# A change to a kernel

A Trainium2 kernel in raw Bass. Each change is traced through the code before it is run; then its result is given, and at the end why.

## The inputs

From the reference program:

~~~python
D_MODEL = 1024
BATCH = 1
SEQ = 512
DEPTH = 2
DEC_BATCH = 1
DEC_SEQ = 32
PAST_LEN = 512
CHUNK = 64
Q_BLOCK = 128
HEAD_DIM = 64
FOX_HEADS = 8
DIFF_HEADS = 4
RWKV_HEADS = 8
FOX_W = FOX_HEADS * HEAD_DIM
DIFF_W = DIFF_HEADS * 2 * HEAD_DIM
RWKV_W = RWKV_HEADS * HEAD_DIM
BRANCH_W = 512
N_BRANCH = 3
DECAY_LORA = 64
AAA_LORA = 64
GATE_LORA = 128
RWKV_IN = 3 * RWKV_W + DECAY_LORA + AAA_LORA + GATE_LORA
ROT_DIM = HEAD_DIM // 4
ROPE_THETA = 500000.0
N_MEM = 256
XATTN_HEADS = 4
XATTN_HEAD_DIM = 128
XATTN_W = XATTN_HEADS * XATTN_HEAD_DIM
FFN_HIDDEN = -(-8 * D_MODEL // (3 * 256)) * 256
IN_SPLITS = (FOX_W, FOX_W, FOX_W, FOX_HEADS, DIFF_W, DIFF_W, DIFF_W, RWKV_IN, N_BRANCH * D_MODEL)
IN_WIDTH = sum(IN_SPLITS)
RWKV_SPLITS = (RWKV_W, RWKV_W, RWKV_W, DECAY_LORA, AAA_LORA, GATE_LORA)
FORGET_BIAS_MEAN = 2.0
RMS_EPS = 1e-6
RWKV_GN_EPS = 64e-5
kernel_name = 'hybrid_fox_diff_rwkv7_stream_step'
~~~

The reference program's inputs, by name, type and shape:

~~~text
x_prompt: float32 [1, 512, 1024]
x_sample: float32 [1, 32, 1024]
mem_prompt: float32 [1, 256, 1024]
cache_fox_k: float32 [2, 1, 512, 8, 64]
cache_fox_v: float32 [2, 1, 512, 8, 64]
cache_fox_logf: float32 [2, 1, 512, 8]
cache_diff_k: float32 [2, 1, 512, 4, 2, 64]
cache_diff_v: float32 [2, 1, 512, 4, 128]
state_rwkv: float32 [2, 1, 8, 64, 64]
state_rwkv_shift: float32 [2, 1, 1792]
cache_mem_k: float32 [2, 1, 256, 4, 128]
cache_mem_v: float32 [2, 1, 256, 4, 128]
norm_mix_pre: float32 [2, 1024]
norm_mix_post: float32 [2, 1024]
w_in: float32 [2, 1024, 7944]
fox_forget_bias: float32 [2, 8]
diff_lambda: float32 [2, 4, 64]
diff_subln: float32 [2, 128]
rwkv_mu: float32 [2, 1792]
rwkv_w0: float32 [2, 512]
rwkv_w2: float32 [2, 64, 512]
rwkv_a0: float32 [2, 512]
rwkv_a2: float32 [2, 64, 512]
rwkv_g2: float32 [2, 128, 512]
rwkv_kk_scale: float32 [2, 512]
rwkv_ka: float32 [2, 512]
rwkv_rk: float32 [2, 8, 64]
rwkv_ln_gain: float32 [2, 512]
rwkv_ln_bias: float32 [2, 512]
w_branch: float32 [2, 3, 512, 1024]
w_out: float32 [2, 1024, 1024]
norm_x_pre: float32 [2, 1024]
norm_x_post: float32 [2, 1024]
norm_mem: float32 [2, 1024]
w_xq: float32 [2, 1024, 512]
w_xkv: float32 [2, 1024, 1024]
w_xo: float32 [2, 512, 1024]
norm_ffn_pre: float32 [2, 1024]
norm_ffn_post: float32 [2, 1024]
w_ffn_in: float32 [2, 1024, 5632]
w_ffn_out: float32 [2, 2816, 1024]
~~~

## The kernel

This version passes the check below. Parts that the changes do not touch are left out, as marked.

~~~python
from contextlib import ExitStack
import math
import numpy as np
import concourse.bass as bass
from concourse import mybir
F32 = mybir.dt.float32
BF16 = mybir.dt.bfloat16
F32R = mybir.dt.float32r
ACT = mybir.ActivationFunctionType
ALU = mybir.AluOpType
AX = mybir.AxisListType
ds = bass.ds
D_MODEL, SEQ, DEPTH, DEC_SEQ, PAST = 1024, 512, 2, 32, 512
CHUNK, HEAD_DIM, FOX_HEADS, DIFF_HEADS, RWKV_HEADS = 64, 64, 8, 4, 8
# ... lines 15 to 19 left out
P = 128
T = SEQ + DEC_SEQ
HT = T // 2
KM = D_MODEL // P
# ... lines 24 to 30 left out
V_LATE, V_GATE, V_BR, V_OUT, V_FFI, V_FFO = 13, 39, 63, 87, 95, 139
# ... lines 32 to 34 left out
CASTS = 19 + 24
FORGET_AT = 2
IN_ORDER = (0, 4, None, 8, 1, 5, 9, 2, 6, 10, 3, 7, 11)
# ... lines 38 to 44 stand in the diff
    if V_BR <= v < V_OUT:
        return 4
    return FFO_SPLIT[(v - V_FFO) % 3] if v >= V_FFO else 8
N_IN, N_BR, N_OUT, N_MEMKV, N_XQ, N_XO, N_FFI, N_FFO = 13, 24, 8, 8, 4, 8, 44, 8
G_IN = 0
G_BR = G_IN + N_IN
G_OUT = G_BR + N_BR
G_MEM = G_OUT + N_OUT
G_XQ = G_MEM + N_MEMKV
G_XO = G_XQ + N_XQ
G_FFI = G_XO + N_XO
G_FFO = G_FFI + N_FFI
TILES = G_FFO + N_FFO
# ... lines 58 to 77 left out
NVEC = _n
# ... lines 79 to 84 left out
GROUP = 32
DIFF_TILES = (4, 0, 1, 2, 3)
RW_LOADS = 10
def constants():
# ... lines 89 to 112 left out
    half = 8
# ... lines 114 to 122 left out
def build_program(nc, A, C_const, C_rope, O):
# ... lines 124 to 128 left out
    with ExitStack() as ctx:
        def sb(name, shape, dt=F32):
            return ctx.enter_context(nc.sbuf_tensor(name, shape, dt))
# ... lines 132 to 135 left out
        def sem(name):
            return ctx.enter_context(nc.semaphore(name))
        xT = sb("xT", [P, KM, T])
        hT, hTR = twins("hT", [P, KM, T])
        ring = sb("ring", [P, RING, 8, P])
        WHI = sb("WHI", [P, 2, 8, P], F32R)
        WLO = sb("WLO", [P, 2, 8, P], F32R)
        brT, brTR = twins("brT", [P, 12, T])
        CB = sb("CB", [P, NCONST])
        identb = sb("identb", [P, P], BF16)
        mfoxb = sb("mfoxb", [P, P], BF16)
        mdiffb = sb("mdiffb", [P, P], BF16)
        ones = sb("ones", [P, P])
# ... lines 149 to 156 stand in the diff
        U, UR = twins("U", [P, NU])
        PS = ctx.enter_context(nc.psum_tensor("PS", [P, 8, 512], F32))
        def const(name):
            return CB[:, _c[name][0]:_c[name][1]]
        def vec(name, i):
            return VT[:, _v[name] + i:_v[name] + i + 1]
# ... lines 163 to 172 left out
        def carver(start=0):
            at = [start]
            def carve(*dims, of=U):
                n = int(np.prod(dims))
                v = of[:, at[0]:at[0] + n]
                at[0] += n
                assert at[0] <= NU, at[0]
                if len(dims) == 1:
                    return v
                names = " ".join("abc"[:len(dims)])
                return v.rearrange(f"p ({names}) -> p {names}", **{"abc"[i]: d for i, d in enumerate(dims)})
            return carve
        cv = carver(0)
        SQ, RS = cv(KM, T), cv(T)
        xtok = cv(5, D_MODEL)
        FOX_BUF = 2 * T + 2 * (T + PAST) + 2 * T + 2 * (4 + 9 + 5) * HEAD_DIM
        cv = carver(FOX_BUF)
        EST = cv(4, T)
# ... lines 191 to 195 left out
        TZ = cv(2, T)
        ONES = cv(SEQ)
        PAST_IN = FOX_BUF + 5 * T + 3 * (T + PAST) + 40 + 2 * T + SEQ
        HH = carver(NU - KM * T)(KM, T, of=UR)
        cv = carver(0)
        FQ, FK, FVR, FPK, FVT, FKT = ([], [], [], [], [], [])
        for _ in range(2):
# ... lines 203 to 205 left out
            FPK.append(cv(2, 4, HEAD_DIM))
            FVT.append(cv(2, 9, HEAD_DIM))
            FKT.append(cv(2, 5, HEAD_DIM))
# ... lines 209 to 214 stand in the diff
        DTMP, DST = cv(T), cv(3, 8)
        DQ, DK, DVR, DPK, DVT, DKT = ([], [], [], [], [], [])
        for h in range(2):
            if h == 1:
                cv = carver(FOX_BUF)
# ... lines 220 to 225 left out
        cv = carver(FOX_BUF + 2 * T + PAST + T + (4 + 9 + 5) * P)
# ... lines 227 to 234 left out
        cv = carver(0)
# ... lines 236 to 238 left out
        BE, KH = cv(9, CHUNK), cv(9, CHUNK)
# ... lines 240 to 244 left out
        PL = [[cv(3, CHUNK) for _ in range(12)] for _ in range(3)]
# ... lines 246 to 248 left out
        GST = cv(2, 2, HT)
# ... lines 250 to 254 left out
        cv = carver(KM * T + T)
        YT, YL = cv(KM, T), carver(KM * T + T)(KM, T, of=UR)
        mtok = carver(2 * KM * T + T)(2, D_MODEL)
        GS = cv(4, T)
# ... lines 259 to 263 left out
        cv = carver(KM * T + T)
# ... lines 265 to 270 left out
        XST = cv(3, 4)
        cv = carver(0)
        GH, GL = cv(KF, T, of=UR), cv(KF, T, of=UR)
# ... lines 274 to 286 stand in the diff
        split_done, part_used, x_split = sem("split_done"), sem("part_used"), sem("x_split")
        tile_done, tile_freed_act, tile_freed_dve = sem("tile_done"), sem("tile_freed_act"), sem("tile_freed_dve")
        bar = sem("phase_ended")
        vec_loaded, vec_turned, vec_ready = sem("vec_loaded"), sem("vec_turned"), sem("vec_ready")
        sq_act, sq_dve, sums_done, rstd_ready, h_ready = (
            sem(n) for n in ("sq_act", "sq_dve", "sums_done", "rstd_ready", "h_ready"))
        est_stored, est_free = [sem(f"est_stored{i}") for i in range(4)], sem("est_free")
        fx_free, df_free = ([sem(f"{n}_free{h}") for h in range(2)] for n in ("fx", "df"))
        rw_free = sem("rw_free")
        xs_free = sem("xs_free")
        rw_gate_loaded = sem("rw_gate_loaded")
        lf_step, lf_turned, lf_put, lf_stored, dc_ready = (
            sem(n) for n in ("lf_step", "lf_turned", "lf_put", "lf_stored", "dc_ready"))
        plf_loaded = sem("plf_loaded")
        fx_loaded = [[sem(f"fx_loaded{b}{h}") for h in range(2)] for b in range(2)]
        fx_stored = [sem("fx_stored0"), sem("fx_stored1")]
        fx_scaled, fx_scores, fx_max, fx_exp, fx_norm, fx_turned, fx_put, fx_out, fx_evac = (
            sem("fx_" + n) for n in ("scaled", "scores", "max", "exp", "norm", "turned", "put", "out", "evac"))
        rope_loaded = sem("rope_loaded")
        df_loaded = [sem("df_loaded0"), sem("df_loaded1")]
        df_stored = [sem("df_stored0"), sem("df_stored1")]
        (df_rot, df_rotated, df_scores, df_max, df_exp, df_comb, df_turned, df_put, df_out, df_sq, df_sum, df_rs,
         df_evac) = (sem("df_" + n) for n in ("rot", "rotated", "scores", "max", "exp", "comb", "turned", "put",
                                             "out", "sq", "sum", "rs", "evac"))
        lo_loaded, lo_mixed, lo_act, lo_done, lo_evac_act, lo_evac_dve, lo_stored = (
            sem("lo_" + n) for n in ("loaded", "mixed", "act", "done", "evac_act", "evac_dve", "stored"))
        (rw_loaded, rw_in, rw_sum, rw_clip, rw_exps, rw_chain, rw_state, rw_final, rw_fin, rw_stored) = (
            sem("rw_" + n) for n in ("loaded", "in", "sum", "clip", "exps", "chain", "state", "final", "fin",
                                     "stored"))
        rp_y, rp_mean, rp_yc, rp_sq, rp_var, rp_rs, rp_done = (
            sem("rp_" + n) for n in ("y", "mean", "yc", "sq", "var", "rs", "done"))
        rw_mm, rw_ev, rw_eva = ([sem(f"rw_{n}{g}") for g in range(3)] for n in ("mm", "ev", "eva"))
        xa_loaded, xa_stored, xa_scores, xa_max, xa_exp, xa_norm, xa_turned, xa_put, xa_out, xa_evac = (
            sem("xa_" + n) for n in ("loaded", "stored", "scores", "max", "exp", "norm", "turned", "put", "out",
                                     "evac"))
        end_turned, end_put, end_stored, end_put2 = (
            sem("end_" + n) for n in ("turned", "put", "stored", "put2"))
        fx_rows, shift_stored, lo_w_loaded = (
            sem(n) for n in ("fx_rows", "shift_stored", "lo_w_loaded"))
        lam_step, x_updated = sem("lam_step"), sem("x_updated")
        y_ready, g_ready = sem("y_ready"), sem("g_ready")
        gt_done, gt_evac, gt_cast, gt_free = sem("gt_done"), sem("gt_evac"), sem("gt_cast"), sem("gt_free")
        gt_stored = [sem("gt_stored0"), sem("gt_stored1")]
        gs_loaded, gs_ready, gs_free = [sem(f"gs_loaded{i}") for i in range(4)], sem("gs_ready"), sem("gs_free")
        late_done, late_evac, late_free = sem("late_done"), sem("late_evac"), sem("late_free")
        late_stored = [sem(f"late_stored{i}") for i in range(4)]
        sums_put = sem("sums_put")
        NBAR = 3
        def phase_end(eng, l, k):
            eng.drain().then_inc(bar, 1)
            eng.wait_ge(bar, (l * NBAR + k + 1) * 4)
        def half(t, h):
            return t[:, h * HT:(h + 1) * HT]
# ... lines 340 to 343 left out
        def _(sp):
# ... lines 345 to 353 left out
            for l in range(DEPTH):
# ... lines 355 to 481 left out
                def gate_load(q):
                    sp.wait_ge(gs_free, l * 24 + q + 1)
                    load(GS[:, q % 4, :], gate_d[q * P:q * P + P, :]).then_inc(gs_loaded[q % 4], 16)
# ... lines 485 to 517 left out
                sp.dma_start(to, otok[0:P if b < 4 else DEC_SEQ, b, 512:]).then_inc(far_half, 16)
            sp.wait_ge(far_half, 6 * 16)
        @block.tensor
        def _(pe):
# ... lines 522 to 527 stand in the diff
                        pe.wait_ge(*((x_loaded, 32) if a == 0 else (far_half, 16)))
                    if a >= 3:
# ... lines 530 to 535 stand in the diff
                       ident[0:DEC_SEQ, 0:DEC_SEQ]).then_inc(setup_pe, 1)
                pe.wait_ge(x_put_act, KM)
                pe.wait_ge(x_updated, KM)
            setup()
            def norm_sum(l, k, a):
# ... lines 541 to 544 left out
                if a == KM - 1:
                    ins.then_inc(sums_done, 1)
            def group_sums(l, k, a0):
                n = P // GROUP
                for a in range(a0, a0 + KM // 2, n):
                    for h in range(2):
                        for i in range(n):
                            pe.wait_ge(sq_act, l * 48 + 8 * k + a + i + 1)
                            ins = mm(PS[GROUP * i:GROUP * i + GROUP, SUM_OF[k] + h, 0:HT], ones[:, 0:GROUP],
                                     half(SQ_OF[k][:, a + i, :], h), start=(a == 0), stop=(a + n == KM))
# ... lines 555 to 561 stand in the diff
            def norm_sums(l, k):
                for a in range(KM):
                    norm_sum(l, k, a)
            def norm_added(l, k):
# ... lines 566 to 572 left out
                ins.then_inc(sums_done, 1)
            def use_slot(l, n):
                pe.wait_ge(slot_loaded[n % RING], 16 * (l * USES[n % RING] + n // RING + 1))
            def freed(l, g, it=0, per=0):
                pe.wait_ge(tile_freed_act, l * TILES + g + 1 + it * per)
                pe.wait_ge(tile_freed_dve, l * TILES + g + 1 + it * per)
# ... lines 579 to 586 left out
            def dense_split(l, g, q, v, rhs, first=True, last=True, it=0, per=0, per_v=None, need=None, exact=False,
                            rot=4, ready=None):
                pe.wait_ge(split_done, l * SPLITS + v + 2 + it * (per if per_v is None else per_v))
                if first:
                    freed(l, g + 4 - rot, it, per)
                kn = depth_of(v)
                for k in range(kn):
                    if need is not None and k % 2 == 0:
                        pe.wait_ge(x_split, l * X_SPLITS + need + k // 2 + 1)
                    if ready is not None:
                        pe.wait_ge(ready[0], ready[1] + k + 1)
                    whi, wlo = (w[:, v % 2, k, :] for w in (WHI, WLO))
                    xhi, xlo = rhs(k)
                    terms = ((whi, xhi), (whi, xlo), (wlo, xhi)) + (((wlo, xlo),) if exact else ())
                    for n, (w, x) in enumerate(terms):
                        for h in range(2):
                            ins = mm(PS[:, 2 * q + h, 0:HT], w, half(x, h), start=(first and k == 0 and n == 0),
                                     stop=(last and k == kn - 1 and n == len(terms) - 1))
                ins.then_inc(tile_done if last else part_used, 1)
            def dense_first(l, g, v, rhs, need, sums=None):
                pe.wait_ge(split_done, l * SPLITS + v + 1 + 2)
                freed(l, g + 1)
                step = 2 if sums is None else 1
                for k0 in range(0, KM, step):
                    pe.wait_ge(x_split, l * X_SPLITS + need + k0 // step + 1)
                    if sums is not None and k0 == KM - 1:
                        group_sums(l, sums, KM // 2)
                    for j in range(2):
                        for k in range(k0, k0 + step):
                            whi, wlo = (w[:, (v + j) % 2, k, :] for w in (WHI, WLO))
                            xhi, xlo = rhs(k)
                            for n, (w, x) in enumerate(((whi, xhi), (whi, xlo), (wlo, xhi))):
                                for h in range(2):
                                    ins = mm(PS[:, 2 * j + h, 0:HT], w, half(x, h), start=(k == 0 and n == 0),
                                             stop=(k == KM - 1 and n == 2))
                        if k == KM - 1:
                            ins.then_inc(tile_done, 1)
                    if sums is not None and k0 == KM // 2:
                        group_sums(l, sums, 0)
# ... lines 626 to 640 stand in the diff
                        pe.wait_ge(plf_loaded, 16 * (l + 1))
                        for b in range(4):
                            ins = tr(PS[0:8, 6, b * P:(b + 1) * P], PLF[:, b, :], ident)
                        ins.then_inc(lf_turned, 1)
                    if v == FORGET_AT + 3:
# ... lines 646 to 648 left out
                        tr(PS[0:DEC_SEQ, 7, 32:40], AF[0:8, SEQ:T], ident[0:8, 0:8]).then_inc(lf_turned, 1)
# ... lines 650 to 665 left out
                pe.wait_ge(tile_freed_act, l * TILES + G_IN + N_IN + 4)
                pe.wait_ge(tile_freed_dve, l * TILES + G_IN + N_IN + 4)
# ... lines 668 to 902 left out
                for it in range(RWKV_HEADS // 4):
                    for p in range(2):
                        g = (l * 2 + it) * 2 + p
                        hp = TP // 2
                        def sums(src):
# ... lines 908 to 934 left out
                        def stage(s, gr):
# ... lines 936 to 946 left out
                            B, K, A, AR = (lambda c: BE[:, ch(c), :], lambda c: KH[:, ch(c), :],
# ... lines 948 to 1023 left out
                        sums(Yx).then_inc(rp_mean, 1)
                        gate(q0 + 3, 0, 0, 4, it)
                        pe.wait_ge(rp_sq, g + 1)
                        sums(GN).then_inc(rp_var, 1)
# ... lines 1028 to 1034 left out
                pe.drain().then_inc(bar, 1)
                def of_branch(i):
                    return lambda k: (BH[:, 4 * i + k, :], brTR[:, 4 * i + k, :])
# ... lines 1038 to 1044 stand in the diff
                    if n in (3, 5):
                        if n == 3:
                            pe.wait_ge(mem_step, l * 4 + 4)
# ... lines 1048 to 1072 left out
                pe.wait_ge(h_ready, l * 24 + 16)
# ... lines 1074 to 1128 left out
                for n in range(N_XO):
                    dense(l, G_XO + n, n % 3, U_XO + n, 4, lambda k, h: half(OX[:, k, :], h), rot=3)
                norm_added(l, 3)
                def ffn_in(it, n0, n_tiles):
                    for n in range(n0, n0 + n_tiles):
# ... lines 1134 to 1140 stand in the diff
                ffn_in(0, 3, 1)
                for it in range(5):
                    ffn_in(it, 4, 8)
                for n in range(N_FFO):
                    k0 = 0
                    for part, kn in enumerate(FFO_SPLIT):
                        dense_split(l, G_FFO + n, n % 3, V_FFO + 3 * n + part,
# ... lines 1148 to 1151 left out
            for c in range(2):
                pe.wait_ge(x_updated, DEPTH * 24 + 4 * c + 4)
# ... lines 1154 to 1162 left out
        def _(act):
            def f(out, in_, func, **kw):
                return act.activation(out, in_, func, **kw)
            def copy(out, in_):
                return act.copy(out, in_)
# ... lines 1168 to 1172 left out
            act.sem_inc(tile_freed_act, 4)
            act.sem_inc(gt_evac, 2)
            act.sem_inc(late_evac, 1)
            act.sem_inc(fx_put, 2)
            for a in range(KM):
                act.wait_ge(setup_pe, a + 1)
                copy(xT[:, a, 0:2 * P], PS[:, 2 + 2 * (a % 3), 0:2 * P]).then_inc(x_put_act, 1)
            act.drain()
            def norm_square(l, k, a):
# ... lines 1182 to 1195 stand in the diff
            def put_squared(l, k, g, n):
                tile(l, g + n)
                for h in range(2):
                    copy(half(hT[:, n, :], h), PS[:, 2 * (n % 3) + h, 0:HT])
                act.drain().then_inc(tile_freed_act, 1)
                f(SQ_OF[k][:, n, :], hT[:, n, :], ACT.Square).then_inc(sq_act, 1)
            def tile(l, g, it=0, per=0):
# ... lines 1203 to 1214 stand in the diff
                        act.drain().then_inc(tile_freed_act, 1)
                        act.wait_ge(lf_step, l * 3 + 1)
                        f(TZ[0:8, 1, :], TZ[0:8, 0, :], ACT.Abs)
                        act.drain()
                        f(TZ[0:8, 1, :], TZ[0:8, 1, :], ACT.Exp, scale=-1.0)
                        act.drain()
                        f(TZ[0:8, 1, :], TZ[0:8, 1, :], ACT.Ln, bias=1.0)
# ... lines 1222 to 1225 left out
                    copy(half(EST[:, e % 4, :], 0), PS[:, 2 * IN_PAIR[v], 0:HT]).then_inc(tile_freed_act, 1)
# ... lines 1227 to 1236 left out
                def late_put(q):
                    act.wait_ge(late_free, l * 2 * N_LATE + q + 1)
                    act.wait_ge(late_done, l * 2 * N_LATE + q + 1)
                    copy(ESTL[:, q % 4, :], PS[:, 7, 0:HT]).then_inc(late_evac, 1)
# ... lines 1241 to 1281 left out
                for it in range(DIFF_HEADS // 2):
                    g = l * 2 + it
                    for h in range(2):
# ... lines 1285 to 1297 left out
                        for k in range(7):
                            if k < 5:
                                i = DIFF_TILES[k]
                                m, n = (P, (i + 1) * P) if i < 4 else (DEC_SEQ, T)
                                for c in range(2):
                                    act.wait_ge(df_max, g * 20 + 10 * h + 2 * k + c + 1)
                                    f(DPB[0:m, k % 3, c, 0:n], diff_scores(k, c)[0:m, 0:n], ACT.Exp,
                                      bias=DST[0:m, k % 3, c:c + 1], accum_out=DST[0:m, k % 3, 2 + c:3 + c])
# ... lines 1306 to 1335 left out
                def gate_cast(q, it=0):
                    v = V_GATE + q
                    c = unit_of(v)
                    kn = depth_of(v)
                    act.wait_ge(slot_loaded[c % RING], 16 * (l * USES[c % RING] + c // RING + 1 + it * 2))
                    copy(WHI[:, v % 2, 0:kn, :].rearrange("p k n -> p (k n)"),
                         ring[:, c % RING, 0:kn, :].rearrange("p k n -> p (k n)"))
                    act.drain().then_inc(gt_cast, 1)
# ... lines 1344 to 1370 left out
                for it in range(RWKV_HEADS // 4):
                    for p in range(2):
# ... lines 1373 to 1389 left out
                        def evac(s, gr):
                            def bank(i, at, k=1):
# ... lines 1392 to 1432 left out
                        for s in range(2):
                            f(GN[:, s * (TP // 2):(s + 1) * (TP // 2)], PS[:, 2 + 2 * s, 0:TP // 2], ACT.Ln,
                              scale=1.0 / HEAD_DIM, bias=eps[:, 1:2])
                        act.drain()
                        f(GN, GN, ACT.Exp, scale=-0.5)
                        act.drain().then_inc(rp_rs, 1)
                        gate_evac(q0 + 3, it)
                        gate_cast(q0 + 5, it)
                sigmoids_and_tanhs()
                act.wait_ge(rp_done, l * 4 + 4)
# ... lines 1443 to 1451 stand in the diff
                    m = n % 4
                    act.wait_ge(gs_loaded[m], 16 * (l * (6 if m > 1 else 5) + n // 4 + (1 if m > 1 else 0)))
                    f(GS[:, n % 4, :], GS[:, n % 4, :], ACT.Sigmoid).then_inc(gs_ready, 1)
                for n in range(N_BR):
                    if n + 2 < N_BR:
                        sigmoid(n + 2)
                    v = V_BR + n + 2
# ... lines 1459 to 1480 left out
                def mem_put(n):
                    s, t = divmod(n, 2)
                    tile(l, G_MEM + n)
                    copy(MKV[:, t, 256 * s:256 * s + 256], PS[:, 2 + n % 4, 0:256]).then_inc(tile_freed_act, 1)
# ... lines 1485 to 1492 left out
                for n in range(N_XQ):
                    tile(l, G_XQ + n)
                    f(half(QX[:, n, :], 0), PS[:, 2 * (n % 4), 0:HT], ACT.Copy, scale=X_DIM ** -0.5) \
                        .then_inc(tile_freed_act, 1)
# ... lines 1497 to 1512 left out
                for b in range(KM):
                    act.wait_ge(x_updated, l * 24 + 16 + b + 1)
                    f(HF[:, b, :], xT[:, b, :], ACT.Copy, scale=vec("norm_ffn_pre", b)).then_inc(h_ready, 1)
                    norm_square(l, 4, b)
                norm_rstd(l, 4, RSF)
                def sigmoids(it, s0, n_slots):
                    for s in range(s0, s0 + n_slots, 2):
                        for m in range(2):
                            n = 2 * s + m
                            act.wait_ge(tile_freed_dve, l * TILES + G_FFI + n + 1 + 4 + it * 8)
                            f(SGF[:, 2 * m + 1, :], SGF[:, 2 * m, :], ACT.Sigmoid)
                            act.drain().then_inc(tile_freed_act, 1 if m == 0 else 3)
# ... lines 1525 to 1537 left out
        def _(dve):
            tt, ts, stt, copy = dve.tensor_tensor, dve.tensor_scalar, dve.scalar_tensor_tensor, dve.tensor_copy
            dve.memset(ones[:, :], 1.0)
            dve.memset(eps[:, 0:1], RMS_EPS)
            dve.memset(eps[:, 1:2], GN_EPS)
            dve.memset(eps[:, 2:3], 10.0 * math.log(2.0))
            dve.sem_inc(tile_freed_dve, 4)
            for s_ in (split_done, rw_free):
                dve.sem_inc(s_, 1)
# ... lines 1547 to 1561 stand in the diff
                if a == KM - 3:
                    ins.then_inc(sq_added, 1)
                else:
                    dve.drain()
            def prenorm(l, k, gain):
                dve.wait_ge(rstd_ready, l * 6 + k + 1)
                for a in range(KM):
                    stt(hT[:, a, :], xT[:, a, :], vec(gain, a), RS, ALU.mult, ALU.mult).then_inc(h_ready, 1)
            def prenorm_split(l, k, gain, hi):
                dve.wait_ge(rstd_ready, l * 6 + k + 1)
                for a in range(0, KM, 2):
                    for b in (a, a + 1):
                        stt(hT[:, b, :], xT[:, b, :], vec(gain, b), RS, ALU.mult, ALU.mult).then_inc(h_ready, 1)
                    hi_a, lo_a, h_a = (x[:, a:a + 2, :].rearrange("p a n -> p (a n)") for x in (hi, hTR, hT))
                    dve.drain()
                    take_high(hi_a, h_a)
                    dve.drain()
                    tt(lo_a, h_a, hi_a.bitcast(F32), ALU.subtract).then_inc(x_split, 1)
            def ffn_gain(a):
                return small[:, 24 + a:25 + a]
            def postnorm(l, k, gain):
                dve.wait_ge(rstd_ready, l * 6 + k + 1)
                for a in range(0, KM + 2, 2):
                    if a >= 2:
                        for b in (a - 2, a - 1):
                            tt(xT[:, b, :], xT[:, b, :], hT[:, b, :], ALU.add).then_inc(x_updated, 1)
                    if a < KM:
                        for b in (a, a + 1):
                            stt(hT[:, b, :], hT[:, b, :], ffn_gain(b) if k == 5 else vec(gain, b), RS, ALU.mult, ALU.mult)
                    dve.drain()
            def tile(l, g, it=0, per=0):
                dve.wait_ge(tile_done, l * TILES + g + 1 + it * per)
            def take_high(hi, src):
                copy(hi, src)
            def split_unit(l, v, it=0, per=0, depth=None):
                n, kn = unit_of(v), depth or depth_of(v)
                hi, lo, w = (x.rearrange("p k n -> p (k n)")
                             for x in (WHI[:, v % 2, 0:kn, :], WLO[:, v % 2, 0:kn, :], ring[:, n % RING, 0:kn, :]))
                dve.wait_ge(slot_loaded[n % RING], 16 * (l * USES[n % RING] + n // RING + 1 + it * (per // RING)))
                take_high(hi, w)
                dve.drain()
                tt(lo, w, hi.bitcast(F32), ALU.subtract)
                dve.drain().then_inc(split_done, 1)
            def split_x(src, hi, lo, tiles):
                for a in range(0, tiles, 2):
                    hi_a, lo_a, src_a = (x[:, a:a + 2, :].rearrange("p a n -> p (a n)") for x in (hi, lo, src))
# ... lines 1608 to 1628 stand in the diff
                    dve.wait_ge(est_free, l * 12 + e + 1)
                    copy(half(EST[:, e % 4, :], 1), PS[:, 2 * IN_PAIR[v] + 1, 0:HT]).then_inc(tile_freed_dve, 1)
                    e += 1
                    if v == 1:
                        dve.wait_ge(vec_loaded, (l + 1) * 16 * 19)
                        tt(lamp[:, :, :], lam4[:, 0:4:2, :], lam4[:, 1:4:2, :], ALU.mult)
# ... lines 1635 to 1809 left out
                for it in range(RWKV_HEADS // 4):
                    for p in range(2):
# ... lines 1812 to 1879 left out
                        def evac(s, gr):
# ... lines 1881 to 1886 left out
                            def bank(i, at, n=64):
# ... lines 1888 to 2055 left out
                def products(it, s0, n_slots):
                    for s in range(s0, s0 + n_slots, 2):
                        for m in range(2):
# ... lines 2059 to 2061 left out
                            if n == 0:
                                dve.wait_ge(rstd_ready, l * 6 + 5)
# ... lines 2064 to 2066 left out
                        for m in range(2):
# ... lines 2068 to 2076 left out
                            dve.wait_ge(tile_freed_act, l * TILES + G_FFI + n + 1 + 4 + it * 8)
# ... lines 2078 to 2083 left out
                            tt(g_lo, mid(gw, T), g_hi.bitcast(F32), ALU.subtract).then_inc(g_ready, 1)
# ... lines 2085 to 2087 left out
                dve.sem_inc(tile_freed_dve, N_FFO)
                for v in range(22):
                    n, part = divmod(v, 3)
                    if part == 2:
                        tile(l, G_FFO + n)
                    else:
                        dve.wait_ge(part_used, l * 16 + 2 * n + part + 1)
# ... lines 2095 to 2101 stand in the diff
        @block.gpsimd
        def _(pool):
            dma = pool.dma_start
            def wait(sem_, value):
                pool.wait_ge(sem_, value)
# ... lines 2107 to 2110 left out
            for l in range(DEPTH):
                for name, row in _v.items():
# ... lines 2113 to 2117 left out
                        src = a.rearrange("l b (r c) -> (l b r) c", c=P)
                    else:
                        src = a.rearrange("l (r c) -> (l r) c", c=P)
# ... lines 2121 to 2134 stand in the diff
                e = 0
                for v, j in enumerate(IN_ORDER):
                    if j is None:
# ... lines 2138 to 2143 stand in the diff
                    e += 1
                    if v == FORGET_AT + 5:
                        wait(dc_ready, l + 1)
                        dma(dcum_d[0], DC[0:8, :]).then_inc(lf_stored, 16)
                        dma(dcum_d[1], NDC[0:8, :]).then_inc(lf_stored, 16)
                        wait(lf_put, l + 1)
                        dma(p_fox_logf[ds(l, 1)].rearrange("l b (t p) h -> p (l b t) h", p=P), LFT[:, 0:4, :]) \
                            .then_inc(lf_stored, 16)
                        dma(s_fox_logf[ds(l, 1)].rearrange("l b t h -> (l b t) h"), LFT[0:DEC_SEQ, 4, :]) \
# ... lines 2153 to 2155 left out
                def late_kept(q):
                    wait(late_stored[q % 4], 16 * (l * (N_LATE // 2) + q // 4 + 1))
                    pool.sem_inc(late_free, 1)
# ... lines 2159 to 2164 stand in the diff
                for it in range(FOX_HEADS // 2):
                    g = l * 4 + it
                    for h in range(2):
                        wait(fx_put, g * 16 + (3, 6)[h] + 2)
                        for t, op, os_ in ((FVT, p_fox_v, s_fox_v), (FKT, p_fox_k, s_fox_k)):
                            dma(op[ds(l, 1), :, :, it * 2 + h, :].rearrange("l b (t p) d -> p (l b t) d", p=P),
# ... lines 2171 to 2175 left out
                    for h in range(2):
                        wait(fx_evac, g * 2 + h + 3)
                        wait(fx_stored[h], (g + 1) * 64)
                        pool.sem_inc(fx_free[h], 1)
                for it in range(DIFF_HEADS // 2):
                    g = l * 2 + it
                    for h in range(2):
                        q0 = 24 + 7 * (2 * it + h)
                        late_store(q0)
                        wait(df_put, g * 18 + 9 * h + 4)
# ... lines 2186 to 2198 left out
                        wait(df_evac, g * 2 + h + 2)
                        wait(df_stored[h], (g + 1) * 64)
# ... lines 2201 to 2204 left out
                for src, to in ((SEQ - 1, p_shift), (T - 1, s_shift)):
                    dma(to[ds(l, 1)].rearrange("l b c -> (l b c)").rearrange("(c o) -> c o", o=1),
                        proj_d[R_RW:R_RW + RWKV_IN, src:src + 1], allow_slow_non_contiguous=True).then_inc(shift_stored, 16)
                def gate_kept(q, it=0):
                    wait(gt_stored[q % 2], 32 * (l * 11 + q // 2 + 1 + it * 4))
                    pool.sem_inc(gt_free, 1)
                def gate_store(q, it=0):
# ... lines 2212 to 2217 stand in the diff
                        gate_kept(q - 1, it)
                def lora_store(p):
                    wait(lo_evac_act, l * 12 + 3 * p + 3)
                    wait(lo_evac_dve, l * 4 + p + 1)
                    if p >= 1:
                        wait(lo_stored, 16 * (l * 4 + p))
# ... lines 2224 to 2232 left out
                for it in range(RWKV_HEADS // 4):
                    for p in range(2):
# ... lines 2235 to 2238 left out
                        wait(rw_fin, g + 1)
                        for h in range(2):
                            r = slice(64 * h, 64 * h + 64)
                            for i, o in enumerate((p_state, s_state)):
                                dma(o[ds(l, 1), :, ds(it * 4 + (2 * p + h), 1), :, :].rearrange("l b h v k -> (l b h v) k"),
                                    XS[r, i, :]).then_inc(rw_stored, 16)
                        gate_store(q0 + 3, it)
                        wait(rw_stored, (g + 1) * 64)
# ... lines 2247 to 2257 stand in the diff
                for t, o in ((0, p_mem_k), (512, p_mem_v)):
                    dma(o[ds(l, 1)].rearrange("l b (t p) h d -> p (l b t) (h d)", p=P), MKV[:, :, t:t + 512]) \
                        .then_inc(xa_stored, 16)
                wait(xa_stored, (l + 1) * 32)
            for b in range(5):
                pool.wait_ge(end_put, b + 1)
                to = y_prompt[0, b * P:(b + 1) * P, 0:512] if b < 4 else y_sample[0, :, 0:512]
                dma(to, otok[0:P if b < 4 else DEC_SEQ, b, 0:512]).then_inc(end_stored, 16)
# ... lines 2266 to 2298 left out
~~~

## The check

Each version is built for the chip and then run in the instruction-level simulator with its race detector on. The run must end, and the outputs must be finite and agree with the reference within bounds. A version can fail by a data race, a semaphore race, a deadlock, NaN or inf, wrong values, a read of memory that it has not written, or a refusal by the build. The simulator fills memory that was never written with NaN and refuses most reads of bytes that still belong to an earlier tile.

## Change 1, to the kernel above

~~~diff
--- before.py
+++ after.py
@@ -38,7 +38,7 @@
 IN_PAIR = (0, 1, 3, 2, 0, 1, 2, 0, 1, 2, 0, 2, 1)
 IN_ROT = (4, 4, 4, 4, 4, 4, 3, 3, 3, 3, 3, 2, 4)
 SPLITS = V_FFO + 8 * len(FFO_SPLIT)
-X_SPLITS = 4 + 6 + 8
+X_SPLITS = 8 + 6 + 8
 def unit_of(v):
     return v if v < V_FFI else v + U_FFI - V_FFI
 def depth_of(v):
@@ -149,8 +149,7 @@
         VT = sb("VT", [P, P])
         small = sb("small", [P, 64])
         eps = sb("eps", [P, 4])
-        lam4 = sb("lam4", [P, 4, HEAD_DIM])
-        lamp = sb("lamp", [P, 2, HEAD_DIM])
+        RSI = sb("RSI", [P, T])
         VR = sb("VR", [P, P])
         PLF = sb("PLF", [P, 4, 8])
         NU = 26000
@@ -209,6 +208,8 @@
         cv = carver(max(PAST_IN, 2 * FOX_BUF))
         FP, FPT = cv(3, T), cv(6, 5 * P)
         FST = cv(3, 4)
+        cv = carver(max(PAST_IN, 2 * FOX_BUF) + 3 * T + 6 * 5 * P + 12)
+        lam4, lamp = cv(4, HEAD_DIM), cv(2, HEAD_DIM)
         ESTL = carver(NU - KM * T - 4 * HT)(4, HT)
         cv = carver(0)
         ROPE = cv(2, T)
@@ -274,13 +275,14 @@
         cv = carver(2 * KF * T)
         RSF, GW = cv(T), cv(2, T)
         SQ_OF = (SQ, SQ1, SQ, SQ, SQ, brT)
-        SUM_OF = (0, 6, 0, 6, 6, 6)
-        SUMS_AT = (1, 2, 4, 5, 7, 8)
+        SUM_OF = (4, 6, 0, 6, 6, 6)
+        SUMS_AT = (2, 3, 5, 6, 8, 9)
+        SUMS = 9
         HF, SGF = brTR[:, 0:KM, :], brT[:, KM:KM + 4, :]
         cv = carver(KM * T + T)
         otok = cv(5, D_MODEL)
-        ident_loaded, consts_loaded, x_loaded, x_put_act, setup_pe, consts_ready = (
-            sem(n) for n in ("ident_loaded", "consts_loaded", "x_loaded", "x_put_act", "setup_pe", "consts_ready"))
+        ident_loaded, consts_loaded, x_loaded, x_put_act, setup_pe, gs_scaled = (
+            sem(n) for n in ("ident_loaded", "consts_loaded", "x_loaded", "x_put_act", "setup_pe", "gs_scaled"))
         mem_loaded, mem_step, mem_turned, mem_ready = (sem("mem_" + n) for n in ("loaded", "step", "turned", "ready"))
         sq_added, far_half = sem("sq_added"), sem("far_half")
         slot_loaded = [sem(f"slot_loaded{i}") for i in range(RING)]
@@ -522,6 +524,9 @@
             mm, tr = pe.matmul, pe.transpose
             ident = const("ident")
             pe.wait_ge(ident_loaded, 16)
+            def vectors(l, bank):
+                pe.wait_ge(vec_loaded, l * 16 * 19 + 16 * 18)
+                tr(PS[:, bank, 0:NVEC], VR[0:NVEC, :], ident[0:NVEC, 0:NVEC]).then_inc(vec_turned, 1)
             def setup():
                 for a in range(KM):
                     if a % 4 == 0:
@@ -530,6 +535,8 @@
                         pe.wait_ge(x_put_act, a - 2)
                         pe.wait_ge(x_updated, a - 2)
                     q = 2 + 2 * (a % 3)
+                    if a == 6:
+                        vectors(0, 0)
                     for b in range(4):
                         tr(PS[:, q + b // 2, b % 2 * P:(b % 2 + 1) * P], xtok[:, b, a * P:(a + 1) * P], ident)
                     tr(PS[:, q + 1, 2 * P:2 * P + DEC_SEQ], xtok[0:DEC_SEQ, 4, a * P:(a + 1) * P],
@@ -555,7 +562,7 @@
                 if a0:
                     ins.then_inc(sums_done, 1)
             def sums_spread(l, k):
-                pe.wait_ge(sums_put, l * 2 + k // 2)
+                pe.wait_ge(sums_put, l * 3 + k // 2 + 1)
                 for h in range(2):
                     ins = mm(PS[:, SUM_OF[k] + h, 0:HT], ones[:, :], half(RS, h), start=True, stop=True)
                 ins.then_inc(sums_done, 1)
@@ -626,15 +633,17 @@
             def of_h(k, h):
                 return half(hT[:, k, :], h)
             for l in range(DEPTH):
-                pe.wait_ge(vec_loaded, (l + 1) * 16 * 19)
-                pe.wait_ge(tile_freed_act, l * TILES + 4)
-                tr(PS[:, 4, 0:NVEC], VR[0:NVEC, :], ident[0:NVEC, 0:NVEC]).then_inc(vec_turned, 1)
-                norm_sums(l, 0)
-                phase_end(pe, l, 0)
+                if l > 0:
+                    pe.wait_ge(tile_freed_act, l * TILES + 4)
+                    vectors(l, 4)
+                pe.drain().then_inc(bar, 1)
                 def of_h_split(k):
                     return HH[:, k, :], hTR[:, k, :]
-                dense_first(l, G_IN, 0, of_h_split, 0)
+                dense_first(l, G_IN, 0, of_h_split, 0, sums=0)
+                sums_spread(l, 0)
                 for v in range(2, N_IN):
+                    if v == FORGET_AT + 1:
+                        pe.wait_ge(rstd_ready, l * 6 + 1)
                     dense_split(l, G_IN + v, IN_PAIR[v], v, of_h_split, exact=(v == FORGET_AT), rot=IN_ROT[v])
                     if v == FORGET_AT + 1:
                         pe.wait_ge(tile_freed_dve, l * TILES + G_IN + FORGET_AT + 5)
@@ -1038,7 +1047,7 @@
                 for n in range(N_BR):
                     if n == 3:
                         pe.wait_ge(gt_evac, l * 48 + 50)
-                    dense_split(l, G_BR + n, n % 4, V_BR + n, of_branch(n % 3), need=4 + 2 * n if n < 3 else None)
+                    dense_split(l, G_BR + n, n % 4, V_BR + n, of_branch(n % 3), need=8 + 2 * n if n < 3 else None)
                 for n in range(N_OUT):
                     dense_split(l, G_OUT + n, n % 3, V_OUT + n, lambda k: (YH[:, k, :], YL[:, k, :]), rot=3,
                                 ready=(y_ready, l * KM) if n == 0 else None)
@@ -1134,7 +1143,7 @@
                         dense_split(l, G_FFI + n, n % 4, V_FFI + n, of_f, it=it, per=8)
                 def of_f(k):
                     return HF[:, k, :], hTR[:, k, :]
-                dense_first(l, G_FFI, V_FFI, of_f, 10, sums=4)
+                dense_first(l, G_FFI, V_FFI, of_f, 14, sums=4)
                 sums_spread(l, 4)
                 ffn_in(0, 2, 1)
                 pe.wait_ge(rstd_ready, l * 6 + 5)
@@ -1182,14 +1191,14 @@
                 act.wait_ge(x_updated, l * 24 + 4 * k + a + 1)
                 f(SQ[:, a, :], xT[:, a, :], ACT.Square).then_inc(sq_act, 1)
             def norm_rstd(l, k, to=RS):
-                if k in (2, 4):
-                    act.wait_ge(sums_done, l * 8 + SUMS_AT[k] - 1)
+                if k in (0, 2, 4):
+                    act.wait_ge(sums_done, l * SUMS + SUMS_AT[k] - 1)
                     for h in range(2):
                         copy(half(RS, h), PS[:, SUM_OF[k] + h, 0:HT])
                     act.drain().then_inc(sums_put, 1)
-                act.wait_ge(sums_done, l * 8 + SUMS_AT[k])
+                act.wait_ge(sums_done, l * SUMS + SUMS_AT[k])
                 for h in range(2):
-                    f(half(RS, h), PS[:, SUM_OF[k] + h, 0:HT], ACT.Ln, scale=1.0 / (D_MODEL * (GROUP if k in (2, 4) else 1)), bias=eps[:, 0:1])
+                    f(half(RS, h), PS[:, SUM_OF[k] + h, 0:HT], ACT.Ln, scale=1.0 / (D_MODEL * (GROUP if k in (0, 2, 4) else 1)), bias=eps[:, 0:1])
                 act.drain()
                 f(to, RS, ACT.Exp, scale=-0.5)
                 act.drain().then_inc(rstd_ready, 1)
@@ -1203,12 +1212,18 @@
                 act.wait_ge(tile_done, l * TILES + g + 1 + it * per)
             for l in range(DEPTH):
                 act.wait_ge(vec_turned, l + 1)
-                copy(VT[:, 0:NVEC], PS[:, 4, 0:NVEC])
+                copy(VT[:, 0:NVEC], PS[:, 0 if l == 0 else 4, 0:NVEC])
                 act.drain().then_inc(vec_ready, 1)
-                for a in range(KM):
+                act.drain().then_inc(bar, 1)
+                def high(a):
+                    act.wait_ge(x_updated, l * 24 + a + 1)
+                    f(HH[:, a, :], xT[:, a, :], ACT.Copy, scale=vec("norm_mix_pre", a)).then_inc(h_ready, 1)
+                for a in range(0, KM, 2):
+                    high(a)
+                    high(a + 1)
                     norm_square(l, 0, a)
-                norm_rstd(l, 0)
-                phase_end(act, l, 0)
+                    norm_square(l, 0, a + 1)
+                norm_rstd(l, 0, RSI[:, :])
                 e = 0
                 for v, j in enumerate(IN_ORDER):
                     if j is None:
@@ -1443,9 +1458,12 @@
                 for q in (22, 23):
                     for h in range(2):
                         act.wait_ge(gt_done, l * 48 + 2 * q + h + 1)
-                        f(half(GS[:, q - 22, :], h), PS[:, 6 + h, 0:HT], ACT.Sigmoid).then_inc(gt_evac, 1)
+                        copy(half(GS[:, q - 22, :], h), PS[:, 6 + h, 0:HT]).then_inc(gt_evac, 1)
+                    gate_cast(q + 2)
+                for q in (22, 23):
+                    act.wait_ge(gs_scaled, l * 2 + q - 21)
+                    f(GS[:, q - 22, :], GS[:, q - 22, :], ACT.Sigmoid)
                     act.drain().then_inc(gs_ready, 1)
-                    gate_cast(q + 2)
                 phase_end(act, l, 1)
                 act.sem_inc(tile_freed_act, N_BR)
                 def sigmoid(n):
@@ -1547,15 +1565,6 @@
             dve.sem_inc(gs_free, 4)
             dve.sem_inc(fx_evac, 2)
             dve.sem_inc(df_evac, 1)
-            for a in range(KM):
-                dve.wait_ge(setup_pe, a + 1)
-                copy(xT[:, a, 2 * P:T], PS[:, 3 + 2 * (a % 3), 0:T - 2 * P]).then_inc(x_updated, 1)
-            dve.wait_ge(ident_loaded, 16)
-            dve.wait_ge(consts_loaded, 16)
-            copy(identb[:, :], const("ident"))
-            copy(mfoxb[:, :], const("mfox"))
-            copy(mdiffb[:, :], const("mdiff"))
-            dve.drain().then_inc(consts_ready, 1)
             def add_square(l, k, a):
                 dve.wait_ge(sq_act, l * 48 + 8 * k + a + 1)
                 ins = tt(SQ_OF[k][:, 0, :], SQ_OF[k][:, 0, :], SQ_OF[k][:, a, :], ALU.add)
@@ -1608,21 +1617,60 @@
                     take_high(hi_a, src_a)
                     dve.drain()
                     tt(lo_a, src_a, hi_a.bitcast(F32), ALU.subtract).then_inc(x_split, 1)
+            def low_in(l, b):
+                dve.wait_ge(h_ready, l * 24 + b + 1)
+                stt(hTR[:, b, :], xT[:, b, :], vec("norm_mix_pre", b), HH[:, b, :].bitcast(F32), ALU.mult, ALU.subtract) \
+                    .then_inc(x_split, 1)
+            def update_and_split(l):
+                def scale(b):
+                    stt(hT[:, b, :], hT[:, b, :], ffn_gain(b), RS, ALU.mult, ALU.mult)
+                def add(b):
+                    tt(xT[:, b, :], xT[:, b, :], hT[:, b, :], ALU.add).then_inc(x_updated, 1)
+                dve.wait_ge(rstd_ready, l * 6 + 6)
+                scale(0)
+                scale(1)
+                dve.drain()
+                add(0)
+                add(1)
+                for b in range(2, KM, 2):
+                    scale(b)
+                    scale(b + 1)
+                    dve.drain()
+                    low_in(l + 1, b - 2)
+                    low_in(l + 1, b - 1)
+                    add(b)
+                    add(b + 1)
+                low_in(l + 1, KM - 2)
+                low_in(l + 1, KM - 1)
+            for a in range(KM):
+                dve.wait_ge(setup_pe, a + 1)
+                copy(xT[:, a, 2 * P:T], PS[:, 3 + 2 * (a % 3), 0:T - 2 * P]).then_inc(x_updated, 1)
+                if a == 4:
+                    split_unit(0, 0)
+                if a == 6:
+                    split_unit(0, 1)
+            dve.drain().then_inc(bar, 1)
+            for b in range(KM):
+                low_in(0, b)
+            dve.wait_ge(ident_loaded, 16)
+            dve.wait_ge(consts_loaded, 16)
+            copy(identb[:, :], const("ident"))
+            copy(mfoxb[:, :], const("mfox"))
+            copy(mdiffb[:, :], const("mdiff"))
             for l in range(DEPTH):
                 dve.wait_ge(vec_ready, l + 1)
                 copy(small[:, 24:24 + KM], VT[:, _v["norm_ffn_post"]:_v["norm_ffn_post"] + KM])
-                split_unit(l, 0)
-                split_unit(l, 1)
-                phase_end(dve, l, 0)
-                prenorm_split(l, 0, "norm_mix_pre", HH)
                 ones_row = ONES[0:8, :]
                 e = 0
                 for v, j in enumerate(IN_ORDER):
                     tile(l, G_IN + v)
                     split_unit(l, v + 2)
                     if j is None:
+                        dve.wait_ge(rstd_ready, l * 6 + 1)
                         for h in range(2):
-                            ts(half(TZ[0:8, 0, :], h), PS[0:8, 6 + h, 0:HT], small[0:8, 20:21], None, ALU.add)
+                            tt(half(TZ[0:8, 0, :], h), PS[0:8, 6 + h, 0:HT], half(RSI[0:8, :], h), ALU.mult)
+                        dve.drain()
+                        ts(TZ[0:8, 0, :], TZ[0:8, 0, :], small[0:8, 20:21], None, ALU.add)
                         dve.drain().then_inc(lf_step, 1)
                         dve.sem_inc(tile_freed_dve, 1)
                         continue
@@ -2095,7 +2143,14 @@
                     split_unit(l, V_FFO + v + 2)
                     if part == 0 and 2 <= n <= KM - 2:
                         add_square(l, 5, n - 1)
-                postnorm(l, 5, "norm_ffn_post")
+                if l == DEPTH - 1:
+                    postnorm(l, 5, "norm_ffn_post")
+                else:
+                    tile(l, G_FFO + N_FFO - 1)
+                    split_unit(l + 1, 0)
+                    split_unit(l + 1, 1)
+                    dve.drain().then_inc(bar, 1)
+                    update_and_split(l)
             for b in (1, 3):
                 dve.wait_ge(end_turned, 5 + b + 1)
                 copy(otok[:, b, 512:], PS[:, (5 + b) % 8, :]).then_inc(end_put2, 1)
@@ -2121,14 +2176,19 @@
                     dma(VR[row:row + n, :], src).then_inc(vec_loaded, 16)
                 dma(small[0:8, 20:21], A["fox_forget_bias"][ds(l, 1)].rearrange("l h -> h l"),
                     allow_slow_non_contiguous=True).then_inc(vec_loaded, 16)
+                dma(PLF[:, :, :], A["cache_fox_logf"][ds(l, 1)].rearrange("l b (t p) h -> p (l b t) h", p=P)) \
+                    .then_inc(plf_loaded, 16)
+                wait(vec_loaded, l * 16 * 19 + 16 * 18)
+                wait(plf_loaded, (l + 1) * 16)
+                phase_end(pool, l, 0)
                 dma(lam4[:, :, :].rearrange("p a b -> p (a b)"),
                     A["diff_lambda"][ds(l, 1)].rearrange("l a b -> l (a b)").to_broadcast([P, 256])) \
                     .then_inc(vec_loaded, 16)
-                dma(PLF[:, :, :], A["cache_fox_logf"][ds(l, 1)].rearrange("l b (t p) h -> p (l b t) h", p=P)) \
-                    .then_inc(plf_loaded, 16)
-                wait(vec_loaded, (l + 1) * 16 * 19)
-                wait(plf_loaded, (l + 1) * 16)
-                phase_end(pool, l, 0)
+                def scaled(t, h=None):
+                    by = RSI[:, :] if h is None else half(RSI, h)
+                    pool.tensor_tensor(t, t, by, ALU.mult)
+                    pool.drain()
+                wait(rstd_ready, l * 6 + 1)
                 def est_kept(e):
                     wait(est_stored[e % 4], 16 * (l * 3 + e // 4 + 1))
                     pool.sem_inc(est_free, 1)
@@ -2138,6 +2198,7 @@
                         continue
                     wait(tile_freed_act, l * TILES + G_IN + v + 5)
                     wait(tile_freed_dve, l * TILES + G_IN + v + 5)
+                    scaled(EST[:, e % 4, :])
                     dma(proj_d[j * P:(j + 1) * P, :], EST[:, e % 4, :]).then_inc(est_stored[e % 4], 16)
                     if e >= 2:
                         est_kept(e - 2)
@@ -2159,6 +2220,7 @@
                 def late_store(q):
                     wait(late_evac, l * 2 * N_LATE + q + 2)
                     r, h = (12 + LATE_ORDER[q // 2]) * P, q % 2
+                    scaled(ESTL[:, q % 4, :], h)
                     dma(proj_d[r:r + P, h * HT:(h + 1) * HT], ESTL[:, q % 4, :]).then_inc(late_stored[q % 4], 16)
                     if q >= 2:
                         late_kept(q - 2)
@@ -2212,6 +2274,7 @@
                     for h in range(2):
                         wait(gt_evac, l * 48 + 2 * q + h + 3 + it * 16)
                         r = GATE_ORDER[q + it * 8] * P
+                        scaled(GST[:, q % 2, h, :], h)
                         dma(gate_d[r:r + P, h * HT:(h + 1) * HT], GST[:, q % 2, h, :]) \
                             .then_inc(gt_stored[q % 2], 16)
                     if q >= 1:
@@ -2247,11 +2310,15 @@
                         pool.sem_inc(xs_free, 1)
                         wait(rp_done, g + 1)
                 gate_kept(21)
+                for q in (22, 23):
+                    wait(gt_evac, l * 48 + 2 * q + 4)
+                    pool.tensor_tensor(GS[:, q - 22, :], GS[:, q - 22, :], RSI[:, :], ALU.mult)
+                    pool.drain().then_inc(gs_scaled, 1)
                 wait(shift_stored, (l + 1) * 32)
                 phase_end(pool, l, 1)
                 wait(gs_free, l * 24 + 28)
                 dma(mtok[:, :, :], A["mem_prompt"].rearrange("b (t p) d -> p (b t) d", p=P)).then_inc(mem_loaded, 16)
-                wait(sums_done, l * 8 + 2)
+                wait(sums_done, l * SUMS + 3)
                 for t, name in ((CKT, "cache_mem_k"), (CVT, "cache_mem_v")):
                     dma(t, A[name][ds(l, 1)].rearrange("l b (t p) h d -> p (l b t) (h d)", p=P)).then_inc(xa_loaded, 16)
                 phase_end(pool, l, 2)
~~~

### Trace

1. Hunks in order.
- `X_SPLITS` becomes 22.
- `lam4` and `lamp` move into `U`; `RSI` takes their place.
- `SUM_OF[0]` becomes 4, `SUMS_AT` is renumbered, and `SUMS = 9`.
- `consts_ready` is replaced by `gs_scaled`.
- PE: `vectors` runs in setup (bank 0) or at layer 1 (bank 4). Layer start uses `dense_first(..., sums=0)`, `sums_spread`, and a wait before v=3. The `need` values become 8 and 14.
- ACT: `norm_rstd` treats k=0 as grouped, `high(a)` writes `HH`, and phase 0 increments `bar` without waiting. Gates 22 and 23 are copied first and get their sigmoid later.
- DVE: `low_in`, `update_and_split`, early unit splits, and the forget tile scaled by `RSI`.
- Pool: lam4 load after phase 0; `scaled` on `EST`, `ESTL`, `GST`; a multiply by `RSI` on `GS`; `SUMS` wait.

2. Space and overlap of `lam4`. FOX_BUF = 1088 + 2112 + 1088 + 2304 = 6592. PAST_IN = 6592 + 2720 + 3168 + 40 + 1088 + 512 = 14120, above 13184. The new carver starts at 14120 + 1632 + 3840 + 12 = 19604, and `lamp` ends at 19988. `ESTL` starts at 26000 - 4352 - 1088 = 20560 and `HH` at 21648. No overlap with either. In layer 1 the lam4 DMA lands where `GL` was. Pool issues it after `phase_end(pool, l, 0)`, which needs `pe.drain().then_inc(bar, 1)`, so PE has finished reading `GL`. Separate SBUF shrinks by 384 words and grows by T = 544, that is 640 bytes.

3. `vec_loaded`. Eighteen DMAs come before lam4, giving 288. `vectors` waits `l * 16 * 19 + 16 * 18`: 288, then 592. Pool waits 288 itself before issuing lam4, so lam4's count cannot stand in for a missing row. 592 is the full total of everything issued so far. DVE's wait for 304 at v==1 needs pool past bar 4. The increments are PE after setup, ACT after `vec_ready`, DVE after its setup copies, and pool. None of the first three waits on lam4 beforehand, so no cycle.

4. Is `bar` ambiguous now that three engines do not wait at phase 0? Each gives one count there. Their phase 1 counts lie behind the late, fox, diff and RWKV work, which needs pool stores made after phase 0. For layer 1 DVE increments after `tile(l, G_FFO + N_FFO - 1)`, long after layer 0's value 12. The four counts for 16 are one per engine. It closes for the printed waits. Whether the sync engine waits on `bar` is in left-out lines.

5. Setup, layer 0. At a=6 PE writes bank 0, and setup tiles use banks 2 to 7. ACT copies bank 0 to `VT` and increments `vec_ready`, then runs `high`. PE first writes bank 0 again in `dense_first` after `x_split`, which follows `h_ready` and hence that copy. Setup ends with `x_put_act` and `x_updated` at 8, so banks 2 and 3 are read out. DVE's `split_unit(0, 0)` at a=4 and `(0, 1)` at a=6 bring `split_done` to 1 + 2 = 3; `dense_first` waits 0 + 0 + 1 + 2 = 3.

6. `dense_first` with sums=0. Step is 1, so waits on `x_split` are 1..8. ACT order is high(0), high(1), square 0, square 1, and so on; DVE's `low_in(b)` needs `h_ready` b+1. At k0=4 PE needs `sq_act` 4, and at k0=7 `sq_act` 8. ACT squares depend only on `x_updated`. DVE in `update_and_split` gives `x_updated` for 0,1 before it waits on `h_ready` 25, so no cycle: trip b=2 waits for high(0), high(1), and the tail waits for high(6), high(7) after add(6), add(7).

7. `low_in` follows `add` with no drain in the tail: can it read a stale `xT[:, 6, :]`? `add(6)` increments `x_updated` on completion, `high(6)` waits for it, its `h_ready` is awaited by `low_in(6)`. The semaphore chain covers the same-engine read-after-write, which the Trainium skill's Vector engine page says DRAIN alone does not. The chain covers the write of `hTR[6]` over `hT[6]` too, since `add(6)` has completed. `scale` to `add` is separated by a drain and, in middle trips, two `low_in` instructions with their waits.

8. `RS` lifetime in layer 1. DVE's scales read it, while ACT's `copy(half(RS, h), ...)` waits `sums_done` 9 + 2 - 1 = 10, produced by `group_sums(.., 4)` after `x_split` 22 + 8. That follows every scale. `SQ` over `GH`: `rstd_ready` 6 follows the last output tile, so PE's reads are over. The same holds for `HH` over `GL`, `RSF` and `GW`.

9. Sum counters. Per layer k=0 gives 1, 2; k=1 gives 3; k=2 gives 4, 5; k=3 gives 6; k=4 gives 7, 8; k=5 gives 9. They match `SUMS_AT`, and pool's `l * SUMS + 3` is still k=1. `sums_put` is awaited at l*3 + 1, 2, 3. The copy into `RS` drains before its increment. Each group has 32 equal rows, and the spread adds 128, giving 32 times the total, which `D_MODEL * GROUP` divides out.

10. Banks 4 and 5. v=2 has pair 3 (banks 6, 7). v=3 has pair 2 (banks 4, 5), and PE waits `rstd_ready` l*6+1 there, after ACT's last read. In layer 1 the vectors use bank 4, read by ACT before any `sq_act` that `group_sums` awaits. Banks 6 and 7 held the k=5 sums; their reader precedes `rstd_ready` 6, which precedes `x_split` 23. No conflict.

11. Deferred scale: does every product get rstd once? Main tiles pass through `scaled(EST[:, e % 4, :])` after both evacuation waits, late ones by half, gates by half, gates 22 and 23 in `GS`, and the forget tile on DVE before its bias. `HH` is a rounded x*gain and `hTR` its remainder, so the sum is x*gain. Printed input paths are all covered.

12. The forget tile: DVE multiplies PSUM bank 6+h by `RSI[0:8]`, one PSUM and one SBUF input, then drains before `ts`. It waits for rstd first. ACT runs `norm_rstd` before its tile loop, so it is reachable. The bias in `small` is covered through `vec_turned` and `vec_ready`.

13. Pool operands are all SBUF, which it may access. `pool.drain()` stands before each DMA. `gt_evac` starts at 2; q=22 needs 48 = 2 + 46 and q=23 needs 50, both halves. ACT waits `gs_scaled` 1 and 2 before its phase 1 increment, pool's multiplies precede its own. PE's wait for 50 needs only the copies. `gate_cast` reuses a weight buffer after both `gt_done` halves.

14. `split_unit(1, 0)` waits for tile 7 of the last product, so both weight buffers are free. `norm_ffn_post` was saved in `small` in layer 0, so overwriting `VT` early does not harm `ffn_gain`. `x_split` needs: 8 + 2n reaches 14 and `ffn` starts at 14, total 22. `ones` and `eps` are set before DVE drains that lead to PE and ACT reads. `consts_ready` has no printed waiter left.

15. Weighing. Every counter agrees and no fault is met. The riskiest access is ACT's write of `RS` and `SQ` after the `bar` increment; against DVE, `RS` closes by `x_split` at k0=7 and `SQ` by `x_updated`. A sync-engine load released by `bar` into `U` below 4896 cannot be judged from the printed lines. The forecast is a pass.

Verdict before the run: it passes the check (chance of passing: 77 in 100).

### Result

The version passed the check. It also gave the right result on a Trainium2 chip.

## Why change 1 passed

A near version failed with a data race:

~~~text
RaceCondition: Single-core race (core 0)
WRITE(U) without proper synchronization with prior op WRITE(U_r_51) which is Activation instruction #14, but this WRITE is only synchronized with Activation instructions through #9. The current op is SDMA packets on SWDGE queue 0 (qPoolDynamic) engines 0,1,2,3,4,5,6,7,8,9,10,11,12,13,14,15 (#19 on engine 0).
Prior Instruction I-24984 : ACT Activation wait:S[x_updated]>=3 out=[dt.float32r@U_r_51_set+22736:[[26000, 128], [1, 544]]] in=[dt.float32@xT_set+1088:[[4352, 128], [1, 544]], 0, dt.float32@VT_set+2:[[128, 128], [1, 1]], 0] func=ActivationFunctionType.Copy  update:S[h_ready]++1
[cut]
~~~

From that version to this one:

~~~diff
--- before.py
+++ after.py
@@ -209,5 +209,5 @@
         FP, FPT = cv(3, T), cv(6, 5 * P)
         FST = cv(3, 4)
-        cv = carver(max(PAST_IN, 2 * FOX_BUF) + 9 * T + 6 * 5 * P)
+        cv = carver(max(PAST_IN, 2 * FOX_BUF) + 3 * T + 6 * 5 * P + 12)
         lam4, lamp = cv(4, HEAD_DIM), cv(2, HEAD_DIM)
         ESTL = carver(NU - KM * T - 4 * HT)(4, HT)
~~~

The place most easily broken is `lam4`, now inside `U`. Pool issues its DMA after `phase_end(pool, l, 0)`. ACT now runs `act.drain().then_inc(bar, 1)` before `high(a)`, so the barrier does not cover ACT's writes of `HH`, and nothing printed orders the two. Only disjoint addresses keep them apart.

`cv = carver(max(PAST_IN, 2 * FOX_BUF) + 3 * T + 6 * 5 * P + 12)` starts at 14120 + 1632 + 3840 + 12 = 19604. `lam4` ends at 19860 and `lamp` at 19988, below `ESTL` at 20560 and `HH` at 21648. The 12 words are `FST`, so the fox buffers end exactly at 19604.

The near version used `9 * T`: 14120 + 4896 + 3840 = 22856, putting `lam4` at 22856 to 23112. `HH[:, 2, :]` occupies 22736 to 23280. The message shows that ACT write at offset 22736, 544 elements, waiting `x_updated` 3, and a DMA on the Pool queue ordered with ACT only through #9 while the write is #14. The message names `U` as the tensor that the DMA writes but does not print the offset. The one-line repair moves only `lam4` and `lamp`, and of these only `lam4` is loaded by a DMA, so the racing DMA is the `lam4` load. The rule comes from the code and the message: a barrier covers only work before each engine's increment.

The trace in hindsight. The forecast was right. Step 2 decided it by placing `lam4` and `lamp` at 19604 to 19988, under `ESTL` and `HH`; recounted, the numbers hold. It closed the real risk by address, and did not say that the `bar` order leaves the DMA free against `high(a)`, which makes the address decisive. Step 15 ranked ACT's writes of `RS` and `SQ` above it.

Steps 4 and 15 left the sync engine's loads open, in left-out lines; the pass settles that for the simulator, and the chip run gave right results. Steps 11 and 14 rest on printed paths only.

To carry over. When an engine's barrier increment moves ahead of its writes and a buffer moves into a shared arena, add up the address range of each DMA issued after the barrier against the ranges that engine then writes.
